# A change to a kernel

A Trainium2 kernel in raw Bass. Each change is traced through the code before it is run; then its result is given, and at the end why.

## The inputs

From the reference program:

~~~python
D_MODEL = 1024
BATCH = 1
SEQ = 512
DEPTH = 2
DEC_BATCH = 8
DEC_SEQ = 1
PAST_LEN = 512
PAGE_SIZE = 128
N_EVEN = (DEPTH + 1) // 2
N_ODD = DEPTH // 2
POOL_WIDTH = D_MODEL // 2
POOL_WINDOWS = (2, 4, 8, 16)
POOL_GROUP = POOL_WIDTH // len(POOL_WINDOWS)
POOL_BUF = max(POOL_WINDOWS) - 1
DIFF_HEADS = 4
DIFF_HALF = 64
DIFF_HEAD_DIM = 2 * DIFF_HALF
DIFF_WIDTH = DIFF_HEADS * DIFF_HEAD_DIM
Q_BLOCK = 128
EVEN_IN = POOL_WIDTH + 3 * DIFF_WIDTH
EVEN_MIX = POOL_WIDTH + DIFF_WIDTH
REL_BUCKETS = 32
REL_MAX_DIST = 128
GDN_HEADS = 8
GDN_DK = 128
GDN_DV = 128
GDN_CONV = 4
GDN_CHUNK = 64
GDN_QKV = GDN_HEADS * (2 * GDN_DK + GDN_DV)
ODD_IN = GDN_QKV + GDN_HEADS * GDN_DV + 2 * GDN_HEADS
D_FF = -(-8 * D_MODEL // (3 * 256)) * 256
EPS = 1e-6
kernel_name = 'hybrid_pool_diffattn_gdn_decode_step'
~~~

The reference program's inputs, by name, type and shape:

~~~text
x_prompt: float32 [1, 512, 1024]
x_sample: float32 [8, 1, 1024]
cache_k: float32 [40, 1, 128, 4, 128]
cache_v: float32 [40, 1, 128, 4, 128]
page_table: int32 [8, 4]
state_pool: float32 [1, 8, 15, 512]
state_conv: float32 [1, 8, 3, 3072]
state_delta: float32 [1, 8, 8, 128, 128]
norm_mix: float32 [2, 1024]
norm_ffn: float32 [2, 1024]
norm_final: float32 [1024]
rel_bias: float32 [32, 4]
w_in_even: float32 [1, 1024, 2048]
pool_w: float32 [1, 4, 128, 128]
pool_scale: float32 [1, 512]
lambda_q1: float32 [1, 64]
lambda_k1: float32 [1, 64]
lambda_q2: float32 [1, 64]
lambda_k2: float32 [1, 64]
subln_w: float32 [1, 128]
w_out_even: float32 [1, 1024, 1024]
w_in_odd: float32 [1, 1024, 4112]
conv_w: float32 [1, 4, 3072]
a_log: float32 [1, 8]
dt_bias: float32 [1, 8]
o_norm: float32 [1, 128]
w_out_odd: float32 [1, 1024, 1024]
w_gate_up: float32 [2, 1024, 5632]
w_down: float32 [2, 2816, 1024]
~~~

## The kernel

This version passes the check below. Parts that the changes do not touch are left out, as marked.

~~~python
import concourse.bass as bass
from concourse import mybir
from contextlib import ExitStack
D, SEQ, NDEC, PAST, PAGE = 1024, 512, 8, 512, 128
T = SEQ + NDEC
CH = T // 2
KD = D // 128
H0, HALF = 4, 64
PW = (2, 4, 8, 16)
DFF = 2816
KF = DFF // 128
HG = 8
ORDER0 = (2, 4, 6, 3, 5, 7, 1, 0)
TILE0 = [2 * u + n for u in ORDER0 for n in range(2)]
GROUPS = TILE0[12:]
# ... lines 16 to 22 stand in the diff
LAM0 = 0.2
NEG = -1e30
# ... lines 25 to 30 left out
FIRST_UNIT, FIRST_TILE, WORDS = {}, {}, []
_u = _t = 0
for _n, _c, _j, _w in PHASES:
    FIRST_UNIT[_n], FIRST_TILE[_n] = _u, _t
    _u, _t = _u + _c, _t + _c * _j
# ... lines 36 to 48 stand in the diff
                 pool_w, pool_state, conv_state, delta_state, rel_tab, onehot, lam_vec, sel64, invcnt, masks,
# ... lines 50 to 52 left out
    MUL, ADD, SUB, MAX, MIN = ALU.mult, ALU.add, ALU.subtract, ALU.max, ALU.min
    ctx = ExitStack()
    with ctx:
        def sb(name, shape, dt=f32):
            return ctx.enter_context(nc.sbuf_tensor(name, shape, dt))
        def sem(name):
            return ctx.enter_context(nc.semaphore(name))
# ... lines 60 to 66 left out
        sq = sb("sq", [128, 2, T])
        ssq = sb("ssq", [128, T])
        par = sb("par", [128, P_N])
        ident = sb("ident", [128, 128])
# ... lines 71 to 77 stand in the diff
        P = ctx.enter_context(nc.psum_tensor("P", [128, 8, 512], f32))
        pm = [P[:, 2 * j:2 * j + 2, 0:CH] for j in range(2)]
        stat = P[:, 4:6, 0:CH]
        def carver():
            at = [0]
# ... lines 83 to 137 left out
        a2 = carver()
        qkvc = a2(6 * T).rearrange("p (s a t) -> p s a t", s=2, a=3)
        sz = a2(2 * T).rearrange("p (s t) -> p s t", s=2)
        oh1 = a2(2 * T).rearrange("p (s t) -> p s t", s=2)
# ... lines 142 to 145 left out
        rs2 = a2(2 * T).rearrange("p (s t) -> p s t", s=2)
        ors1 = a2(T)
        yn1 = a2(T)
# ... lines 149 to 151 left out
        tail = a2(24 * 11).rearrange("p (a t) -> p a t", t=11)
        cext = a2(24 * NDEC * 4).rearrange("p (a b t) -> p a b t", a=24, b=NDEC)
        cw = a2(96).rearrange("p (i a) -> p i a", i=4)
# ... lines 155 to 161 stand in the diff
        dS = a2(2 * 1024).rearrange("p (s n) -> p s n", s=2)
        um = a2(512)
        krow, urow = a2(128), a2(128)
        kpad, upadd = a2(64), a2(64)
        od, t8, qkp = a2(8), a2(8), a2(8)
        ud = upadd.rearrange("p (t x) -> p t x", t=2)[:, :, 0:4]
# ... lines 168 to 176 stand in the diff
            "p (k n) -> p k n", k=KD) for i in range(2))
# ... lines 178 to 195 left out
        outs, dve_step, pool_step, act_step = sem("outs"), sem("dve_step"), sem("pool_step"), sem("act_step")
# ... lines 197 to 207 left out
        d_ready, pool_ps, m_hi, m_lo = sem("d_ready"), sem("pool_ps"), sem("m_hi"), sem("m_lo")
        osq, ostat, oln, ors_ready, yn_ready, n_hi, n_lo = (sem("osq"), sem("ostat"), sem("oln"), sem("ors_ready"),
                                                            sem("yn_ready"), sem("n_hi"), sem("n_lo"))
        dsq, dstat, dln, drs_ready = sem("dsq"), sem("dstat"), sem("dln"), sem("drs_ready")
        dext = sem("dext")
        l1_in, l1_free, ab_split, ab_ps, ab_step, rows_ready, tok_ps, tok_done = (
            sem("l1_in"), sem("l1_free"), sem("ab_split"), sem("ab_ps"), sem("ab_step"), sem("rows_ready"),
            sem("tok_ps"), sem("tok_done"))
# ... lines 216 to 221 stand in the diff
            e = next(e for e, tiles in HEAD_TILES.items() if name in tiles)
            at = [i for i, t in enumerate(HEAD_TILES[e]) if t == name]
            h, i = divmod(n - 1, len(at))
            return head_done[e], len(HEAD_TILES[e]) * h + at[i] + 1
        st_in = [sem(f"st_in{i}") for i in range(2)]
        st_out = [sem(f"st_out{i}") for i in range(2)]
        dprep, kqs_ps, du, du_ps, krow_s, urow_s, um_s, outer_ps, sdec, snew, zsilu = (
            sem("dprep"), sem("kqs_ps"), sem("du"), sem("du_ps"), sem("krow_s"),
            sem("urow_s"), sem("um_s"), sem("outer_ps"), sem("sdec"), sem("snew"), sem("zsilu"))
        o1sq, o1stat, o1ln, o1rs, yo, yz, m1_hi, m1_lo = (sem("o1sq"), sem("o1stat"), sem("o1ln"), sem("o1rs"),
# ... lines 232 to 237 left out
        def paired(ap):
            return ap.rearrange("p (c n) -> p c n", c=2)
        @block.sync
        def _(sp):
# ... lines 242 to 352 left out
        def _(pool):
            steps = [0]
            def link(ins):
                steps[0] += 1
                ins.then_inc(pool_step, 1)
                pool.wait_ge(pool_step, steps[0])
# ... lines 359 to 361 left out
            nc.gpsimd.memset(ones[:, :], 1.0)
            nc.gpsimd.memset(onesD[:, :], 1.0 / D)
# ... lines 364 to 370 stand in the diff
            pool.nop().then_inc(consts, 1)
# ... lines 372 to 379 left out
            def sum_squares(b, n=KD):
                for k in range(n):
                    pool.wait_ge(sq_ready, KD * b + k + 1)
                    if k == 0:
                        pool.wait_ge(stat_ready, b)
                        ins = nc.gpsimd.tensor_copy(ssq[:, :], sq[:, 0, :])
                    else:
                        ins = nc.gpsimd.tensor_tensor(ssq[:, :], ssq[:, :], sq[:, k % 2, :], ADD)
# ... lines 388 to 394 left out
            for i, g in enumerate(GROUPS):
# ... lines 396 to 398 left out
                for l in range(g + 1):
                    s, lo = 1 << l, (2 << l) - 1
# ... lines 401 to 431 left out
            nc.gpsimd.memset(rows[0:40, :], 0.0)
            nc.gpsimd.memset(kpad, 0.0)
# ... lines 434 to 440 stand in the diff
                                      ).then_inc(tail_done, 1)
            def decode_conv(h, kinds):
# ... lines 443 to 447 left out
                for i in range(4):
                    wt = cw[:, i, a].unsqueeze(2).to_broadcast([128, n, NDEC])
                    link(nc.gpsimd.tensor_tensor(dst if i == 0 else ctmp[:, 0:n, :], cext[:, a, :, i], wt, MUL))
# ... lines 451 to 472 stand in the diff
                nc.gpsimd.tensor_tensor(yn1, yn1, sz[:, h % 2, :], MUL).then_inc(yz, 1)
            def gate_lo(h):
                pool.wait_ge(m1_hi, h + 1)
                nc.gpsimd.tensor_tensor(ml1[:, h, :], yn1, mh1[:, h, :], SUB).then_inc(m1_lo, 1)
            def two(ap):
                return ap.rearrange("p (t x) -> p t x", t=2)
# ... lines 479 to 491 stand in the diff
                return msk[:, i, :].unsqueeze(1).to_broadcast([128, 4, 128])
# ... lines 493 to 513 stand in the diff
                nc.gpsimd.tensor_tensor(q[:, 0:SEQ], q[:, 0:SEQ], gamB, MUL).then_inc(S["qd"], 1)
                if n >= 0:
# ... lines 516 to 536 stand in the diff
            ffn_up(1)
            sum_squares(4, KD - 1)
        @block.scalar
        def _(act):
            def split_hi(u, j, words):
                act.wait_ge(w_in[j], 16)
                nc.scalar.activation(wh[:, j, 0:words], stage[:, j, 0:words], ACT.Copy, scale=WS).then_inc(hi_ready, 1)
# ... lines 544 to 555 left out
            def norm_tile(b, k, name):
                act.wait_ge(pm_free, FIRST_TILE[name] + k + 1)
                if b < 4:
                    nc.scalar.activation(zh[:, k, :], hT[:, k, :], ACT.Copy,
                                         scale=par[:, NORM[b] + k:NORM[b] + k + 1]).then_inc(z_hi, 1)
# ... lines 561 to 625 left out
            def head_factor(h):
                act.wait_ge(ostat, h + 1)
                nc.scalar.activation(ors[h % 2], P[:, 3 if h < 3 else 4, :], ACT.Ln, bias=epsc[:, 1:2]).then_inc(oln, 1)
                act.wait_ge(oln, h + 1)
                nc.scalar.activation(ors[h % 2], ors[h % 2], ACT.Exp, scale=-0.5).then_inc(ors_ready, 1)
# ... lines 631 to 648 left out
            for s in range(16):
# ... lines 650 to 676 left out
                if s == 9:
# ... lines 678 to 680 left out
                    for g in range(NPG):
                        ins = nc.scalar.activation(
# ... lines 683 to 727 left out
            nc.scalar.activation(wabh.rearrange("p k n -> p (k n)"), wabf, ACT.Copy, scale=WS).then_inc(ab_split, 1)
            nc.scalar.activation(gate[0:8, 2:3], gate[0:8, 0:1], ACT.Exp).then_inc(ab_step, 1)
            act.wait_ge(ab_step, 2)
            nc.scalar.activation(rowt[32:40, 1, :], rowt[32:40, 0, :], ACT.Exp, scale=-1.0)
# ... lines 732 to 755 stand in the diff
            def head_square(h):
# ... lines 757 to 760 left out
                nc.scalar.activation(ssq[:, :], oh1[:, h % 2, :], ACT.Square).then_inc(o1sq, 1)
            def head_factor(h):
# ... lines 763 to 769 stand in the diff
                act.wait_ge(yz, h + 1)
                nc.scalar.activation(mh1[:, h, :], yn1, ACT.Copy).then_inc(m1_hi, 1)
            next_split("in1", 0, 0)
# ... lines 773 to 780 stand in the diff
            def evac(dst, bank, ready, name, h):
                act.wait_ge(*G(ready, h + 1))
                nc.scalar.activation(dst, P[:, bank, :], ACT.Copy).then_inc(S[name], 1)
            for h in range(HG):
                p, n = h + 1, h - 1
# ... lines 786 to 817 stand in the diff
                    act.wait_ge(*G("x_ps", 3 * h + l + 1))
                    nc.scalar.activation(dt2_x, P[:, 5, :], ACT.Copy).then_inc(S["x"], 1)
                    if l == 0:
# ... lines 821 to 823 left out
                        nc.scalar.activation(krow[0:36, :], P[0:36, 4, 32:160], ACT.Copy).then_inc(krow_s, 1)
                    if l == 1:
                        act.wait_ge(du_ps, h + 1)
                        nc.scalar.activation(urow[0:36, :], P[0:36, 4, 160:288], ACT.Copy).then_inc(urow_s, 1)
                if p < HG:
                    next_split("in1", p, 0)
                evac(kbg_w, 4, "w_ps", "w", h)
                if p < HG:
# ... lines 832 to 844 stand in the diff
# ... lines 845 to 866 left out
        def _(dve):
            steps = [0]
            def link(ins):
                steps[0] += 1
                ins.then_inc(dve_step, 1)
                dve.wait_ge(dve_step, steps[0])
# ... lines 873 to 894 left out
            for k in range(2, KD):
                dve.wait_ge(sq_ready, k + 1)
                ins = nc.vector.tensor_tensor(ssq[:, :], ssq[:, :], sq8[:, k, :], ADD)
# ... lines 898 to 1087 left out
            def leave(h, kind):
                t = FIRST_TILE["in1"] + 4 * h + kind
                acc = pm[kind % 2] if h == 0 else pm[0]
                dve.wait_ge(mm_done, t + 1)
                if kind == 3:
                    if h >= 2:
                        dve.wait_ge(yz, h - 1)
                    dst = sz[:, h % 2, :]
                else:
                    e = 3 * h + kind
                    if e >= 2:
                        dve.wait_ge(tail_done, e - 1)
                    dst = pre[:, e % 2, 3:3 + T]
                nc.vector.tensor_tensor(paired(dst), acc, paired(rstd[:, :]), MUL).then_inc(pm_free, 1)
# ... lines 1102 to 1113 left out
            def convolve(h, kind, i):
                a, e = 8 * kind + h, 3 * h + kind
                x, c = pre[:, e % 2, :], qkvc[:, h % 2, kind, 0:SEQ]
                if i == 0:
                    dve.wait_ge(pm_free, FIRST_TILE["in1"] + 4 * h + kind + 1)
                    ins = nc.vector.tensor_scalar(c, x[:, 0:SEQ], cw[:, 0, a:a + 1], None, MUL)
                else:
                    dve.wait_ge(conv_done, 4 * e + i)
                    ins = nc.vector.scalar_tensor_tensor(out=c, in0=x[:, i:i + SEQ], scalar=cw[:, i, a:a + 1], in1=c,
                                                         op0=MUL, op1=ADD)
                ins.then_inc(conv_done, 1)
# ... lines 1125 to 1140 left out
            def split_quarter(u, j, c):
                q = slice(c * UQ, (c + 1) * UQ)
                dve.wait_ge(hi_ready, u + 1)
                ins = nc.vector.scalar_tensor_tensor(out=wl[:, j, q], in0=stage[:, j, q], scalar=WS,
                                                     in1=wh[:, j, q], op0=MUL, op1=SUB)
                if c == 3:
                    ins.then_inc(lo_ready, 1)
            def four(ap):
                return ap.rearrange("p (c n) -> p c n", c=4)
            def mask(i):
                return msk[:, i, :].unsqueeze(1).to_broadcast([128, 4, 128])
            def add(dst, bank, src, ready, name, count, op=ADD):
                dve.wait_ge(*G(ready, count))
                if op == ADD:
                    nc.vector.tensor_tensor(dst, P[:, bank, :], src, ADD).then_inc(S[name], 1)
                else:
                    nc.vector.tensor_tensor(dst, src, P[:, bank, :], SUB).then_inc(S[name], 1)
# ... lines 1158 to 1183 left out
            def decode_state(h):
                dve.wait_ge(outer_ps, h + 1)
# ... lines 1186 to 1272 stand in the diff
                        nc.vector.tensor_copy(dst, P[:, 3, cc]).then_inc(S["s"], 1)
                    else:
                        dve.wait_ge(*G("s", 4 * h + c))
                        nc.vector.scalar_tensor_tensor(out=dst, in0=sping[:, (c - 1) % 2, :],
                                                       scalar=gamB[:, c * 128 + 127:c * 128 + 128], in1=P[:, 3, cc],
                                                       op0=MUL, op1=ADD).then_inc(S["s"], 1)
                    if p < HG:
# ... lines 1280 to 1285 stand in the diff
            name = "dn1"
# ... lines 1287 to 1308 left out
        def _(pe):
# ... lines 1310 to 1505 left out
                def ready(k):
                    if k < 4:
                        pe.wait_ge(m_lo, GROUPS.index(k) + 1)
                    else:
                        pe.wait_ge(n_lo, 5 if k == 7 else 4)
# ... lines 1511 to 1592 left out
            for k in range(KD):
                for w, x in ((wabh, zh), (wabh, zl), (wabl, zh)):
                    for c in range(2):
                        mm = nc.tensor.matmul(P[0:40, 4 + c, 0:CH], w[:, k, :], x[:, k, c * CH:(c + 1) * CH],
                                              start=(k == 0 and w is wabh and x is zh),
# ... lines 1598 to 1613 stand in the diff
                mm.then_inc(o1stat, 1)
            def project_part(h, part):
                kind, k = divmod(part, KD)
                u, n = 2 * h + kind // 2, kind % 2
                if k == 0:
                    pe.wait_ge(hi_ready, FIRST_UNIT["in1"] + u + 1)
                    pe.wait_ge(lo_ready, FIRST_UNIT["in1"] + u + 1)
# ... lines 1621 to 1628 left out
            def chunks(bank, lhs, rhs, name):
                for c in range(4):
                    cc = slice(c * 128, (c + 1) * 128)
                    mm = nc.tensor.matmul(P[:, bank, cc], lhs[:, cc], rhs[:, cc], start=True, stop=True)
                mm.then_inc(S[name], 1)
            def turn(bank, src, name):
                for c in range(4):
                    cc = slice(c * 128, (c + 1) * 128)
                    mm = nc.tensor.transpose(P[:, bank, cc], src[:, cc], ident[:, :])
                mm.then_inc(S[name], 1)
# ... lines 1639 to 1646 stand in the diff
                                         ident[0:40, 0:40])
            mm.then_inc(tok_ps, 1)
            def output_part(k):
                if k == 0:
                    pe.wait_ge(hi_ready, FIRST_UNIT["out1"] + 1)
                    pe.wait_ge(lo_ready, FIRST_UNIT["out1"] + 1)
# ... lines 1653 to 1657 left out
            for h in range(HG):
                q, k, v = (qkvc[:, h % 2, i, 0:SEQ] for i in range(3))
                done, calls = [0], [0]
                def fill(n):
                    first = 28 if h == HG - 1 else 0
                    last = 28 if h == HG - 2 else 32
                    for part in range(first + done[0], min(first + done[0] + n, last)):
                        project_part(min(h + 1, HG - 1), part)
                        done[0] += 1
                    if h == HG - 1 and done[0] >= 4:
                        calls[0] += 1
                        if calls[0] in OUT1_CALLS:
                            output_part(OUT1_CALLS.index(calls[0]))
                ready(h, "selb")
# ... lines 1672 to 1721 stand in the diff
                    nc.tensor.matmul(P[:, 4, 2 * b:2 * b + 2], dS[:, h % 2, b * 128:(b + 1) * 128],
                                     qkvc[:, h % 2, 0:2, SEQ + b], start=True, stop=True)
                nc.tensor.matmul(P[:, 4, 16:24], ones[:, :], qkp, start=True, stop=True)
                nc.tensor.transpose(P[0:36, 4, 32:160], kpad[:, 0:36], ident[:, :]).then_inc(kqs_ps, 1)
                ready(h, "bv")
                for l in range(3):
                    src = yb if l % 2 == 0 else ya
                    pe.wait_ge(*G("xt", 4 * h + l + 1))
# ... lines 1730 to 1736 stand in the diff
                            mm = nc.tensor.matmul(P[:, 2 + c, :], krow[32 * c:32 * c + 4, :],
# ... lines 1738 to 1753 left out
                for c in range(4):
                    cc = slice(c * 128, (c + 1) * 128)
# ... lines 1756 to 1758 left out
                    if c > 0:
                        pe.wait_ge(*G("s", 4 * h + c))
                        nc.tensor.matmul(P[:, 2, cc], kbg_w[:, cc], s_prev, start=True, stop=True
                                         ).then_inc(S["ws_ps"], 1)
# ... lines 1763 to 1774 stand in the diff
                fill(4)
# ... lines 1776 to 1778 left out
            phase_in_two("out1", mh1, ml1, HG - 1, len(OUT1_CALLS), out1_mid, lambda k: pe.wait_ge(m1_lo, k + 1))
# ... lines 1780 to 1795 left out
NORM = (P_MIX, P_FFN, P_MIX + 8, P_FFN + 8)
def kernel(**inputs):
# ... lines 1798 to 1806 left out
    def rows(v):
# ... lines 1808 to 1878 left out
~~~

## The check

Each version is built for the chip and then run in the instruction-level simulator with its race detector on. The run must end, and the outputs must be finite and agree with the reference within bounds. A version can fail by a data race, a semaphore race, a deadlock, NaN or inf, wrong values, a read of memory that it has not written, or a refusal by the build. The simulator fills memory that was never written with NaN and refuses most reads of bytes that still belong to an earlier tile.

## Change 1, to the kernel above

~~~diff
--- before.py
+++ after.py
@@ -16,7 +16,7 @@
 TILE_AT = {0: 6, 1: 7, 2: 8, 4: 9, 5: 10, 6: 11, 8: 12, 9: 13, 10: 14, 12: 15}
 SPLIT_AT = {0: 4, 2: 5, 5: 6, 8: 7, 10: 8, 13: 9}
 POOL_AT = (11, 13, 14, 15)
-OUT1_CALLS = (4, 5, 8, 10, 12, 15, 16)
+OUT1_CALLS = (2, 3, 4, 5, 8, 10, 12)
 NPG = PAST // PAGE
 WS = 64.0
 EPS = 1e-6
@@ -36,13 +36,13 @@
     WORDS += [_w] * _c
 UNITS = _u
 HEAD_TILES = {
-    "pe": ["gb_ps", "qk_ps", "kk_ps", "tk_ps", "n_ps", "tkb_ps", "d2_ps", "dt2_ps", "d4_ps", "dt4_ps", "y2_ps", "tv_ps",
-           "d8_ps", "y3_ps", "y4_ps"] + ["x_ps", "z_ps", "v_ps"] * 3 + ["w_ps", "u_ps", "ds_ps"] +
+    "pe": ["gb_ps", "kk_ps", "qk_ps", "n_ps", "tk_ps", "tkb_ps", "d2_ps", "dt2_ps", "d4_ps", "dt4_ps", "y2_ps",
+           "d8_ps", "y3_ps", "tv_ps", "y4_ps"] + ["x_ps", "z_ps", "v_ps"] * 3 + ["w_ps", "u_ps", "ds_ps"] +
           ["ws_ps", "ds_ps"] * 3 + ["o_ps"],
-    "act": ["gam", "gd", "et", "kd4", "nf", "kd", "d2", "d4", "dt4", "bv", "d8", "x", "x", "x", "w", "o"],
-    "dve": ["ex", "bd", "kb", "nt", "dt", "at", "d", "y1", "dt2", "kp", "y2", "y3", "xt"] + ["z", "xt"] * 3 +
+    "act": ["gam", "gd", "et", "kd4", "nf", "kd", "d2", "d4", "dt4", "d8", "bv", "x", "x", "x", "w", "o"],
+    "dve": ["ex", "bd", "kb", "nt", "dt", "d", "at", "y1", "dt2", "kp", "y2", "y3", "xt"] + ["z", "xt"] * 3 +
            ["u", "s"] * 4,
-    "pool": ["selb", "ets", "eti", "kbg", "om", "om", "om", "qd"],
+    "pool": ["selb", "kbg", "om", "om", "om", "qd"],
 }
 P_MIX, P_FFN, P_FIN, P_POOL, P_SUB, P_ONORM, P_N = 0, 16, 32, 40, 44, 45, 46
 def hybrid_trunk(nc, xT, w_in0, w_out0, w_gu, w_dn, w_in1, w_out1, params, convw, wab, gates, cache_k, cache_v, pages,
@@ -71,7 +71,7 @@
         ones = sb("ones", [128, 128])
         onesD = sb("onesD", [128, 128])
         onesH = sb("onesH", [128, 128])
-        epsc = sb("epsc", [128, 3])
+        epsc = sb("epsc", [128, 4])
         pt = sb("pt", [1, NDEC * NPG], i32)
         ARENA = 30936
         arena = sb("arena", [128, ARENA])
@@ -155,7 +155,11 @@
         msk = a2(6 * 128).rearrange("p (m n) -> p m n", m=6)
         rows = a2(T)
         tokm = a2(4 * 40).rearrange("p (c n) -> p c n", c=4)
-        selb = a2(2 * 2 * 128).rearrange("p (s m n) -> p s m n", s=2, m=2)
+        selb = a2(2 * 128).rearrange("p (m n) -> p m n", m=2)
+        sel3 = a2(2 * 128, mybir.dt.bfloat16).rearrange("p (s n) -> p s n", s=2)
+        g3, b3 = (a2(T, mybir.dt.bfloat16) for _ in range(2))
+        pick3 = a2(8)
+        qq = [sq[:, 0, :], rs2[:, 0, :]]
         gD, bD = (a2(64).rearrange("p (h b) -> p h b", h=HG) for _ in range(2))
         gate = a2(8)
         d4, kd4 = a2(4), a2(4)
@@ -168,9 +172,12 @@
         kd2 = kpad.rearrange("p (t x) -> p t x", t=2)[:, :, 0:4]
         pick = a2(4)
         ctmp = a2(24).rearrange("p (a b) -> p a b", a=3)
-        (et, ets_nf_u, gamB, kbg_w, nt_z, At, dd, ddt, off1, off2, off3, d2_8, dt2_x, ya, yb, Kd, Kp, bV) = (
+        (et, nf_u, gamB, kbg_w, nt_z, At, dd, ddt, off1, off2, off3, d2_8, dt2_x, ya, yb, Kd, Kp, bV) = (
             rest[:, i * 512:(i + 1) * 512] for i in range(18))
         offs = (off1, off2, off3)
+        bf40 = [ya[:, 0:260].bitcast(mybir.dt.bfloat16), yb[:, 0:260].bitcast(mybir.dt.bfloat16),
+                bV[:, 0:260].bitcast(mybir.dt.bfloat16)]
+        left = oh1[:, 1, :]
         rowt = rest[:, 0:4 * T].rearrange("p (s t) -> p s t", s=4)
         wabf = rest[:, 4 * T:4 * T + 320]
         wabh, wabl = (rest[:, 4 * T + 320 + 160 * i:4 * T + 480 + 160 * i].bitcast(f16).rearrange(
@@ -216,6 +223,7 @@
         conv_done, tail_done, convd_done, csilu = (sem("conv_done"), sem("tail_done"), sem("convd_done"),
                                                    sem("csilu"))
         nsq, nstat, nln, nrs, nq = sem("nsq"), sem("nstat"), sem("nln"), sem("nrs"), sem("nq")
+        nqq, o1sum, rows3 = sem("nqq"), sem("o1sum"), sem("rows3")
         head_done = {e: sem(f"head_{e}") for e in HEAD_TILES}
         S = {n: head_done[e] for e, tiles in HEAD_TILES.items() for n in tiles}
         def G(name, n):
@@ -364,7 +372,8 @@
             nc.gpsimd.memset(onesH[:, :], 1.0 / 128)
             nc.gpsimd.memset(epsc[:, 0:1], EPS * WS * WS)
             nc.gpsimd.memset(epsc[:, 1:2], EPS)
-            nc.gpsimd.memset(epsc[:, 2:3], EPS * 128)
+            nc.gpsimd.memset(epsc[:, 2:3], EPS)
+            nc.gpsimd.memset(epsc[:, 3:4], EPS * EPS * 128)
             nc.gpsimd.memset(upad[:, :, 0:16], 0.0)
             nc.gpsimd.memset(qk2, 0.0)
             link(nc.gpsimd.memset(sel, 0.0))
@@ -434,7 +443,13 @@
             nc.gpsimd.memset(upadd, 0.0)
             link(nc.gpsimd.tensor_tensor(pick[0:36, :], ident[0:36, 0:4], ident[0:36, 32:36], ADD))
             nc.gpsimd.memset(pre[:, :, 0:3], 0.0).then_inc(l1_free, 1)
+            nc.gpsimd.memset(g3[0:72, :], 0.0)
+            nc.gpsimd.memset(b3[0:72, :], 0.0)
             pool.wait_ge(l1_in, 16 * 5)
+            nc.gpsimd.tensor_scalar(msk[:, 1, :], msk[:, 0, :], 1.0, -NEG, SUB, MUL)
+            nc.gpsimd.tensor_tensor(msk[:, 2, :], msk[:, 2, :], ident[:, :], SUB)
+            link(nc.gpsimd.tensor_tensor(pick3[0:72, :], ident[0:72, 0:8], ident[0:72, 32:40], ADD))
+            link(nc.gpsimd.tensor_tensor(pick3[0:72, :], pick3[0:72, :], ident[0:72, 64:72], ADD))
             def tail_of(h, kind):
                 pool.wait_ge(pm_free, FIRST_TILE["in1"] + 4 * h + kind + 1)
                 nc.gpsimd.tensor_copy(tail[:, 8 * kind + h, :], pre[:, (3 * h + kind) % 2, SEQ:SEQ + 11]
@@ -451,22 +466,32 @@
                     if i > 0:
                         link(nc.gpsimd.tensor_tensor(dst, dst, ctmp[:, 0:n, :], ADD))
                 pool.nop().then_inc(convd_done, 1)
-            def square(h, kind):
-                pool.wait_ge(csilu, 3 * h + kind + 1)
+            def square_q(h):
+                pool.wait_ge(csilu, 3 * h + 1)
+                if h >= 2:
+                    pool.wait_ge(o1sum, h - 1)
+                x = qkvc[:, h % 2, 0, :]
+                nc.gpsimd.tensor_tensor(qq[h % 2], x, x, MUL).then_inc(nqq, 1)
+            def square_k(h):
+                pool.wait_ge(csilu, 3 * h + 2)
                 if h >= 1:
-                    pool.wait_ge(nstat, 2 * h)
-                x = qkvc[:, h % 2, kind, :]
-                nc.gpsimd.tensor_tensor(sq[:, kind, :], x, x, MUL).then_inc(nsq, 1)
-            def normalize(h, kind):
-                pool.wait_ge(nrs, 2 * h + kind + 1)
-                x = qkvc[:, h % 2, kind, :]
-                nc.gpsimd.tensor_tensor(x, x, rs2[:, kind, :], MUL).then_inc(nq, 1)
+                    pool.wait_ge(nstat, h)
+                x = qkvc[:, h % 2, 1, :]
+                nc.gpsimd.tensor_tensor(sq[:, 1, :], x, x, MUL).then_inc(nsq, 1)
+            def normalize_k(h):
+                pool.wait_ge(nrs, h + 1)
+                x = qkvc[:, h % 2, 1, :]
+                nc.gpsimd.tensor_tensor(x, x, rs2[:, 1, :], MUL).then_inc(nq, 1)
             def select_head(h):
-                if h >= 2:
-                    pool.wait_ge(*G("gb_ps", h - 1))
-                nc.gpsimd.tensor_copy(selb[0:40, h % 2, 0, :], ident[0:40, h:h + 1].to_broadcast([40, 128]))
-                nc.gpsimd.tensor_copy(selb[0:40, h % 2, 1, :], ident[0:40, 32 + h:33 + h].to_broadcast([40, 128])
-                                      ).then_inc(S["selb"], 1)
+                if h == 0:
+                    nc.gpsimd.tensor_copy(selb[0:40, 0, :], ident[0:40, 0:1].to_broadcast([40, 128]))
+                    nc.gpsimd.tensor_copy(selb[0:40, 1, :], ident[0:40, 32:33].to_broadcast([40, 128])
+                                          ).then_inc(S["selb"], 1)
+                else:
+                    if h >= 3:
+                        pool.wait_ge(*G("gb_ps", h - 1))
+                    nc.gpsimd.tensor_copy(sel3[0:72, h % 2, :], pick3[0:72, h:h + 1].to_broadcast([72, 128])
+                                          ).then_inc(S["selb"], 1)
             def gate_out(h):
                 pool.wait_ge(yo, h + 1)
                 pool.wait_ge(zsilu, h + 1)
@@ -479,13 +504,12 @@
             tail_of(0, 0)
             tail_of(0, 1)
             decode_conv(0, (0, 1))
-            square(0, 0)
-            square(0, 1)
+            square_k(0)
+            square_q(0)
             tail_of(0, 2)
             decode_conv(0, (2,))
             select_head(0)
-            normalize(0, 0)
-            normalize(0, 1)
+            normalize_k(0)
             def four(ap):
                 return ap.rearrange("p (c n) -> p c n", c=4)
             def mask(i):
@@ -493,21 +517,17 @@
             for h in range(HG):
                 p, n = h + 1, h - 1
                 q, k = qkvc[:, h % 2, 0, :], qkvc[:, h % 2, 1, :]
-                pool.wait_ge(nq, 2 * h + 2)
+                pool.wait_ge(nq, h + 1)
                 if h >= 1:
                     pool.wait_ge(kqs_ps, h)
                 nc.gpsimd.tensor_copy(kd2, two(k[:, SEQ:]))
                 nc.gpsimd.tensor_tensor(qkp, q[:, SEQ:], k[:, SEQ:], MUL).then_inc(dprep, 1)
-                pool.wait_ge(*G("et", h + 1))
-                nc.gpsimd.tensor_tensor(four(ets_nf_u), four(et), mask(1), MUL).then_inc(S["ets"], 1)
-                pool.wait_ge(*G("ets", h + 1))
-                nc.gpsimd.tensor_tensor(four(et), four(et), mask(0), MUL).then_inc(S["eti"], 1)
                 pool.wait_ge(*G("gam", h + 1))
                 pool.wait_ge(*G("kk_ps", h + 1))
                 nc.gpsimd.tensor_tensor(kbg_w, kbg_w, gamB, MUL).then_inc(S["kbg"], 1)
                 pool.wait_ge(*G("nf", h + 1))
                 for l in range(3):
-                    nc.gpsimd.tensor_tensor(four(offs[l]), four(ets_nf_u), mask(3 + l), MUL).then_inc(S["om"], 1)
+                    nc.gpsimd.tensor_tensor(four(offs[l]), four(nf_u), mask(3 + l), MUL).then_inc(S["om"], 1)
                 if n >= 0:
                     gate_out(n)
                 pool.wait_ge(*G("qk_ps", h + 1))
@@ -516,21 +536,20 @@
                     gate_lo(n)
                 if p < HG:
                     tail_of(p, 0)
-                    tail_of(p, 1)
                 pool.wait_ge(kqs_ps, h + 1)
                 pool.wait_ge(*G("gd", h + 1))
                 v = dS[:, h % 2, :].rearrange("p (b n) -> p b n", b=NDEC)
                 nc.gpsimd.tensor_tensor(v, v, gD[:, h, :].unsqueeze(2).to_broadcast([128, NDEC, 128]), MUL
                                         ).then_inc(sdec, 1)
                 if p < HG:
+                    select_head(p)
+                    tail_of(p, 1)
                     decode_conv(p, (0, 1))
-                    select_head(p)
                     tail_of(p, 2)
-                    square(p, 0)
-                    square(p, 1)
+                    square_k(p)
+                    square_q(p)
                     decode_conv(p, (2,))
-                    normalize(p, 0)
-                    normalize(p, 1)
+                    normalize_k(p)
             gate_out(HG - 1)
             gate_lo(HG - 1)
             sum_squares(3)
@@ -732,24 +751,23 @@
             nc.scalar.activation(rowt[0:8, 1, :], rowt[0:8, 1, :], ACT.Exp).then_inc(ab_step, 1)
             act.wait_ge(ab_step, 3)
             nc.scalar.activation(rowt[0:8, 1, :], rowt[0:8, 1, :], ACT.Ln, bias=ones[0:8, 0:1]).then_inc(ab_step, 1)
-            def norm_l2(h, kind):
-                m = 2 * h + kind
-                act.wait_ge(nstat, m + 1)
+            def norm_l2(h):
+                act.wait_ge(nstat, h + 1)
                 if h >= 1:
-                    act.wait_ge(nq, m - 1)
-                nc.scalar.activation(paired(rs2[:, kind, :]), stat, ACT.Ln, scale=128.0 if kind == 0 else 1.0,
-                                     bias=epsc[:, 2:3] if kind == 0 else epsc[:, 1:2]).then_inc(nln, 1)
-                act.wait_ge(nln, m + 1)
-                nc.scalar.activation(rs2[:, kind, :], rs2[:, kind, :], ACT.Exp, scale=-0.5).then_inc(nrs, 1)
+                    act.wait_ge(nq, h)
+                nc.scalar.activation(paired(rs2[:, 1, :]), stat, ACT.Ln, bias=epsc[:, 2:3]).then_inc(nln, 1)
+                act.wait_ge(nln, h + 1)
+                nc.scalar.activation(rs2[:, 1, :], rs2[:, 1, :], ACT.Exp, scale=-0.5).then_inc(nrs, 1)
             def silu_qk(h):
                 act.wait_ge(convd_done, 2 * h + 1)
                 for kind in range(2):
                     act.wait_ge(conv_done, 12 * h + 4 * kind + 4)
                     x = qkvc[:, h % 2, kind, :]
                     nc.scalar.activation(x, x, ACT.Silu).then_inc(csilu, 1)
-            def silu_vz(h):
+            def silu_z(h):
                 act.wait_ge(pm_free, FIRST_TILE["in1"] + 4 * h + 4)
                 nc.scalar.activation(sz[:, h % 2, :], sz[:, h % 2, :], ACT.Silu).then_inc(zsilu, 1)
+            def silu_v(h):
                 act.wait_ge(convd_done, 2 * h + 2)
                 act.wait_ge(conv_done, 12 * h + 12)
                 nc.scalar.activation(qkvc[:, h % 2, 2, :], qkvc[:, h % 2, 2, :], ACT.Silu).then_inc(csilu, 1)
@@ -763,7 +781,7 @@
                 act.wait_ge(o1stat, h + 1)
                 if h >= 1:
                     act.wait_ge(yo, h)
-                nc.scalar.activation(paired(ors1), stat, ACT.Ln, bias=epsc[:, 1:2]).then_inc(o1ln, 1)
+                nc.scalar.activation(paired(ors1), stat, ACT.Ln, bias=epsc[:, 3:4]).then_inc(o1ln, 1)
                 act.wait_ge(o1ln, h + 1)
                 nc.scalar.activation(ors1, ors1, ACT.Exp, scale=-0.5).then_inc(o1rs, 1)
             def head_hi(h):
@@ -773,8 +791,7 @@
             act.preload_act_table(ACT.Silu)
             silu_qk(0)
             act.preload_act_table_set("natural_log_exp_and_others")
-            norm_l2(0, 0)
-            norm_l2(0, 1)
+            norm_l2(0)
             act.wait_ge(tok_ps, 1)
             nc.scalar.activation(tokm, P[:, 6, 0:160].rearrange("p (c n) -> p c n", c=4), ACT.Copy
                                  ).then_inc(tok_done, 1)
@@ -786,32 +803,32 @@
                 act.wait_ge(*G("gb_ps", h + 1))
                 nc.scalar.activation(gamB, P[:, 2, :], ACT.Exp).then_inc(S["gam"], 1)
                 nc.scalar.activation(gD[:, h, :], P[:, 7, 0:8], ACT.Exp).then_inc(S["gd"], 1)
-                if n >= 0:
-                    head_factor(n)
                 act.wait_ge(*G("ex", h + 1))
                 nc.scalar.activation(et, et, ACT.Exp).then_inc(S["et"], 1)
                 nc.scalar.activation(kd4, d4, ACT.Exp).then_inc(S["kd4"], 1)
-                act.preload_act_table(ACT.Silu)
                 next_split("in1", h, 1)
-                silu_vz(h)
-                act.wait_ge(*G("d", h + 1))
-                evac(ets_nf_u, 6, "n_ps", "nf", h)
+                if n >= 0:
+                    head_factor(n)
+                evac(nf_u, 3, "n_ps", "nf", h)
                 act.wait_ge(*G("tk_ps", h + 1))
                 act.wait_ge(*G("kd4", h + 1))
                 for c in range(4):
-                    ins = nc.scalar.activation(Kd[:, c * 128:(c + 1) * 128], P[:, 7, c * 128:(c + 1) * 128], ACT.Copy,
+                    ins = nc.scalar.activation(Kd[:, c * 128:(c + 1) * 128], P[:, 5, c * 128:(c + 1) * 128], ACT.Copy,
                                                scale=kd4[:, c:c + 1])
                 ins.then_inc(S["kd"], 1)
                 evac(d2_8, 2, "d2_ps", "d2", h)
-                evac(dd, 6, "d4_ps", "d4", h)
+                act.preload_act_table(ACT.Silu)
+                silu_z(h)
+                evac(dd, 3, "d4_ps", "d4", h)
                 act.wait_ge(*G("y1", h + 1))
                 evac(ddt, 7, "dt4_ps", "dt4", h)
+                silu_v(h)
+                evac(d2_8, 6, "d8_ps", "d8", h)
                 act.wait_ge(*G("tv_ps", h + 1))
                 for c in range(4):
                     ins = nc.scalar.activation(bV[:, c * 128:(c + 1) * 128], P[:, 5, c * 128:(c + 1) * 128], ACT.Copy,
                                                scale=tokm[:, c, 32 + h:33 + h])
                 ins.then_inc(S["bv"], 1)
-                evac(d2_8, 3, "d8_ps", "d8", h)
                 if n >= 0:
                     head_hi(n)
                 for l in range(3):
@@ -832,13 +849,11 @@
                     silu_qk(p)
                 act.preload_act_table_set("natural_log_exp_and_others")
                 if p < HG:
-                    norm_l2(p, 0)
+                    norm_l2(p)
                 act.wait_ge(*G("o_ps", h + 1))
                 if h >= 2:
                     act.wait_ge(yo, h - 1)
                 nc.scalar.activation(oh1[:, h % 2, 0:SEQ], P[:, 7, :], ACT.Copy).then_inc(S["o"], 1)
-                if p < HG:
-                    norm_l2(p, 1)
                 head_square(h)
             head_factor(HG - 1)
             head_hi(HG - 1)
@@ -1186,87 +1201,110 @@
                 dve.wait_ge(sdec, h + 1)
                 v = dS[:, h % 2, :].rearrange("p (c n) -> p c n", c=2)
                 nc.vector.tensor_tensor(v, P[:, 2:4, :], v, ADD).then_inc(snew, 1)
+            def add_query(h):
+                dve.wait_ge(o1sq, h + 1)
+                dve.wait_ge(nqq, h + 1)
+                nc.vector.scalar_tensor_tensor(out=ssq[:, :], in0=qq[h % 2], scalar=EPS * 128 * 128, in1=ssq[:, :],
+                                               op0=MUL, op1=ADD).then_inc(o1sum, 1)
+            def gate_pieces():
+                hi, mid, lo = (t[0:40, :] for t in bf40)
+                rest40 = left[0:40, :]
+                link(nc.vector.tensor_copy(hi, rows[0:40, :]))
+                link(nc.vector.tensor_tensor(rest40, rows[0:40, :], hi, SUB))
+                link(nc.vector.tensor_copy(mid, rest40))
+                link(nc.vector.tensor_tensor(rest40, rest40, mid, SUB))
+                link(nc.vector.tensor_copy(lo, rest40))
+                for i, t in enumerate((hi, mid, lo)):
+                    nc.vector.tensor_copy(g3[32 * i:32 * i + 8, :], t[0:8, :])
+                    ins = nc.vector.tensor_copy(b3[32 * i:32 * i + 8, :], t[32:40, :])
+                ins.then_inc(rows3, 1)
+            gate_pieces()
             dve.wait_ge(tok_done, 1)
             for h in range(HG):
                 p, n = h + 1, h - 1
                 k = qkvc[:, h % 2, 1, 0:SEQ]
+                if n >= 0:
+                    add_query(n)
                 dve.wait_ge(*G("gd", h + 1))
                 for c in range(4):
-                    nc.vector.tensor_scalar(et[:, c * 128:(c + 1) * 128], P[:, 2, c * 128:(c + 1) * 128],
-                                            tokm[:, c, h:h + 1], 0.0, SUB, MIN)
+                    nc.vector.scalar_tensor_tensor(out=et[:, c * 128:(c + 1) * 128], in0=P[:, 2, c * 128:(c + 1) * 128],
+                                                   scalar=tokm[:, c, h:h + 1], in1=msk[:, 1, :], op0=SUB, op1=MIN)
                 nc.vector.tensor_tensor(d4, P[:, 2, :].rearrange("p (c n) -> p c n", c=4)[:, :, 127],
                                         tokm[:, :, h], SUB).then_inc(S["ex"], 1)
                 nc.vector.tensor_copy(bD[:, h, :], P[:, 7, 8:16]).then_inc(S["bd"], 1)
-                dve.wait_ge(nq, 2 * h + 2)
+                dve.wait_ge(nq, h + 1)
                 nc.vector.tensor_tensor(kbg_w, P[:, 3, :], k, MUL).then_inc(S["kb"], 1)
-                for i in range(4):
-                    convolve(h, 2, i)
-                dve.wait_ge(*G("ets", h + 1))
+                dve.wait_ge(*G("et", h + 1))
                 dve.wait_ge(*G("kk_ps", h + 1))
-                nc.vector.tensor_tensor(nt_z, P[:, 4, :], ets_nf_u, MUL).then_inc(S["nt"], 1)
+                nc.vector.tensor_tensor(nt_z, P[:, 6, :], et, MUL).then_inc(S["nt"], 1)
                 dve.wait_ge(*G("nt", h + 1))
                 nc.vector.tensor_tensor(four(ddt), four(nt_z), mask(2), MUL).then_inc(S["dt"], 1)
-                dve.wait_ge(*G("eti", h + 1))
+                dve.wait_ge(*G("n_ps", h + 1))
+                nc.vector.tensor_tensor(four(dd), four(P[:, 3, :]), mask(2), MUL).then_inc(S["d"], 1)
                 dve.wait_ge(*G("qk_ps", h + 1))
-                nc.vector.tensor_tensor(At, P[:, 5, :], et, MUL).then_inc(S["at"], 1)
-                dve.wait_ge(*G("n_ps", h + 1))
-                nc.vector.tensor_tensor(four(dd), four(P[:, 6, :]), mask(2), MUL).then_inc(S["d"], 1)
-                if p < HG:
-                    leave(p, 0)
-                else:
-                    leave(h, 3)
+                nc.vector.tensor_tensor(At, P[:, 7, :], et, MUL).then_inc(S["at"], 1)
                 dve.wait_ge(*G("dt", h + 1))
                 nc.vector.scalar_tensor_tensor(out=four(ya), in0=four(ddt), scalar=-1.0,
                                                in1=ident[:, :].unsqueeze(1).to_broadcast([128, 4, 128]),
                                                op0=MUL, op1=ADD).then_inc(S["y1"], 1)
                 if n >= 0:
                     head_scale(n)
+                convolve(h, 2, 0)
+                convolve(h, 2, 1)
+                dve.wait_ge(*G("dt2_ps", h + 1))
+                nc.vector.tensor_copy(dt2_x, P[:, 6, :]).then_inc(S["dt2"], 1)
+                dve.wait_ge(*G("tkb_ps", h + 1))
+                nc.vector.tensor_copy(Kp, P[:, 4, :]).then_inc(S["kp"], 1)
+                if p < HG:
+                    leave(p, 0)
+                else:
+                    leave(h, 3)
+                convolve(h, 2, 2)
+                convolve(h, 2, 3)
+                dve.wait_ge(*G("y1", h + 1))
+                add(yb, 2, ya, "y2_ps", "y2", h + 1)
+                for c in range(4):
+                    split_quarter(FIRST_UNIT["in1"] + 2 * h + 3, 1, c)
+                dve.wait_ge(*G("y2", h + 1))
+                add(ya, 4, yb, "y3_ps", "y3", h + 1)
                 if p < HG:
                     convolve(p, 0, 0)
                     convolve(p, 0, 1)
-                dve.wait_ge(*G("dt2_ps", h + 1))
-                nc.vector.tensor_copy(dt2_x, P[:, 3, :]).then_inc(S["dt2"], 1)
-                dve.wait_ge(*G("tkb_ps", h + 1))
-                nc.vector.tensor_copy(Kp, P[:, 4, :]).then_inc(S["kp"], 1)
-                for c in range(4):
-                    split_quarter(FIRST_UNIT["in1"] + 2 * h + 3, 1, c)
-                dve.wait_ge(*G("y1", h + 1))
-                add(yb, 2, ya, "y2_ps", "y2", h + 1)
+                dve.wait_ge(*G("y3", h + 1))
+                add(yb, 3, ya, "y4_ps", "xt", h + 1)
                 if p < HG:
                     convolve(p, 0, 2)
                     convolve(p, 0, 3)
-                dve.wait_ge(*G("y2", h + 1))
-                add(ya, 4, yb, "y3_ps", "y3", h + 1)
-                dve.wait_ge(*G("y3", h + 1))
-                if p < HG:
-                    leave(p, 1)
-                    convolve(p, 1, 0)
-                add(yb, 6, ya, "y4_ps", "xt", h + 1)
-                if p < HG:
-                    for i in range(1, 4):
-                        convolve(p, 1, i)
                 for l in range(3):
                     src, dst = (yb, ya) if l % 2 == 0 else (ya, yb)
                     dve.wait_ge(*G("z_ps", 3 * h + l + 1))
                     nc.vector.tensor_copy(nt_z, P[:, 7, :]).then_inc(S["z"], 1)
-                    if p < HG and l == 2:
-                        leave(p, 2)
+                    if p < HG and l == 0:
+                        leave(p, 1)
                     dve.wait_ge(*G("xt", 4 * h + l + 1))
                     add(dst, 6, src, "v_ps", "xt", 3 * h + l + 1, SUB)
                     if l == 0:
                         decode_update(h)
+                        if p < HG:
+                            convolve(p, 1, 0)
                     elif l == 1:
                         decode_rows(h)
+                        if p < HG:
+                            convolve(p, 1, 1)
+                            convolve(p, 1, 2)
                     else:
                         decode_state(h)
+                        if p < HG:
+                            convolve(p, 1, 3)
+                            leave(p, 2)
                 dve.wait_ge(*G("u_ps", h + 1))
-                nc.vector.tensor_copy(ets_nf_u, P[:, 5, :]).then_inc(S["u"], 1)
+                nc.vector.tensor_copy(nf_u, P[:, 5, :]).then_inc(S["u"], 1)
                 for c in range(4):
                     cc = slice(c * 128, (c + 1) * 128)
                     if c > 0:
                         dve.wait_ge(*G("ws_ps", 3 * h + c))
                         dve.wait_ge(*G("u", 4 * h + c))
-                        nc.vector.tensor_tensor(ets_nf_u[:, cc], ets_nf_u[:, cc], P[:, 2, cc], SUB).then_inc(S["u"], 1)
+                        nc.vector.tensor_tensor(nf_u[:, cc], nf_u[:, cc], P[:, 2, cc], SUB).then_inc(S["u"], 1)
                     dve.wait_ge(*G("ds_ps", 4 * h + c + 1))
                     dst = sall[:, h, :] if c == 3 else sping[:, c % 2, :]
                     if c == 0:
@@ -1280,6 +1318,7 @@
                         split_quarter(FIRST_UNIT["in1"] + 2 * p + 2, 0, c)
                 if p < HG - 1:
                     leave(p, 3)
+            add_query(HG - 1)
             head_scale(HG - 1)
             project_out("out1", 3)
             ffn_up(1, 3)
@@ -1598,16 +1637,14 @@
                                               stop=(k == KD - 1 and w is wabl))
             mm.then_inc(ab_ps, 1)
             unit("in1", 0, 1, zh, zl)
-            def stat_l2(h, kind):
-                pe.wait_ge(nsq, 2 * h + kind + 1)
-                if kind == 1:
-                    pe.wait_ge(nln, 2 * h + 1)
+            def stat_l2(h):
+                pe.wait_ge(nsq, h + 1)
                 for c in range(2):
-                    mm = nc.tensor.matmul(stat[:, c, :], ones[:, :], sq[:, kind, c * CH:(c + 1) * CH],
+                    mm = nc.tensor.matmul(stat[:, c, :], ones[:, :], sq[:, 1, c * CH:(c + 1) * CH],
                                           start=True, stop=True)
                 mm.then_inc(nstat, 1)
             def stat_head(h):
-                pe.wait_ge(o1sq, h + 1)
+                pe.wait_ge(o1sum, h + 1)
                 for c in range(2):
                     mm = nc.tensor.matmul(stat[:, c, :], onesH[:, :], ssq[:, c * CH:(c + 1) * CH],
                                           start=True, stop=True)
@@ -1639,8 +1676,7 @@
             def ready(h, *names):
                 for n in names:
                     pe.wait_ge(*G(n, h + 1))
-            stat_l2(0, 0)
-            stat_l2(0, 1)
+            stat_l2(0)
             pe.wait_ge(rows_ready, 1)
             for c in range(4):
                 mm = nc.tensor.transpose(P[:, 6, 40 * c:40 * c + 40], rows[0:40, c * 128:(c + 1) * 128],
@@ -1672,50 +1708,59 @@
                 if h >= 1:
                     pe.wait_ge(*G("s", 4 * h))
                     ready(h - 1, "o")
-                nc.tensor.matmul(P[:, 2, :], selb[0:40, h % 2, 0, :], rows[0:40, 0:SEQ], start=True, stop=True)
-                nc.tensor.matmul(P[:, 3, :], selb[0:40, h % 2, 1, :], rows[0:40, 0:SEQ], start=True, stop=True)
-                nc.tensor.matmul(P[:, 7, 0:8], selb[0:40, h % 2, 0, :], rows[0:40, SEQ:], start=True, stop=True)
-                nc.tensor.matmul(P[:, 7, 8:16], selb[0:40, h % 2, 1, :], rows[0:40, SEQ:], start=True, stop=True
-                                 ).then_inc(S["gb_ps"], 1)
+                if h == 0:
+                    for m in range(2):
+                        nc.tensor.matmul(P[:, 2 + m, :], selb[0:40, m, :], rows[0:40, 0:SEQ], start=True, stop=True)
+                    for m in range(2):
+                        mm = nc.tensor.matmul(P[:, 7, 8 * m:8 * m + 8], selb[0:40, m, :], rows[0:40, SEQ:],
+                                              start=True, stop=True)
+                else:
+                    if h == 1:
+                        pe.wait_ge(rows3, 1)
+                    for m, t in enumerate((g3, b3)):
+                        nc.tensor.matmul(P[:, 2 + m, :], sel3[0:72, h % 2, :], t[0:72, 0:SEQ], start=True, stop=True)
+                    for m, t in enumerate((g3, b3)):
+                        mm = nc.tensor.matmul(P[:, 7, 8 * m:8 * m + 8], sel3[0:72, h % 2, :], t[0:72, SEQ:],
+                                              start=True, stop=True)
+                mm.then_inc(S["gb_ps"], 1)
+                fill(3)
+                pe.wait_ge(nq, h + 1)
+                ready(h, "kb")
+                chunks(6, k, kbg_w, "kk_ps")
+                ready(h, "gd", "bd")
+                chunks(7, k, q, "qk_ps")
+                fill(2)
                 if h >= 1:
-                    pe.wait_ge(nln, 2 * h + 2)
+                    pe.wait_ge(nln, h + 1)
                     stat_head(h - 1)
-                fill(2)
-                pe.wait_ge(nq, 2 * h + 2)
+                ready(h, "nt")
+                turn(3, nt_z, "n_ps")
+                fill(3)
                 if h >= 1:
                     pe.wait_ge(o1ln, h)
-                chunks(5, k, q, "qk_ps")
-                ready(h, "kb")
-                chunks(4, k, kbg_w, "kk_ps")
-                ready(h, "gd", "bd")
-                turn(7, k, "tk_ps")
-                fill(3)
-                ready(h, "nt")
-                turn(6, nt_z, "n_ps")
-                fill(2)
+                else:
+                    pe.wait_ge(nln, 1)
+                turn(5, k, "tk_ps")
                 ready(h, "kbg")
                 turn(4, kbg_w, "tkb_ps")
-                fill(1)
                 ready(h, "d", "dt", "gam")
                 chunks(2, ddt, dd, "d2_ps")
-                chunks(3, dd, ddt, "dt2_ps")
+                chunks(6, dd, ddt, "dt2_ps")
                 fill(3)
-                ready(h, "d2", "dt2", "nf", "kd")
-                chunks(6, dt2_x, d2_8, "d4_ps")
+                ready(h, "d2", "dt2", "nf", "at")
+                chunks(3, dt2_x, d2_8, "d4_ps")
                 chunks(7, d2_8, dt2_x, "dt4_ps")
                 ready(h, "y1")
                 chunks(2, d2_8, ya, "y2_ps")
-                ready(h, "at")
+                fill(3)
+                ready(h, "d4", "dt4", "y2", "kp", "kd")
+                chunks(6, ddt, dd, "d8_ps")
+                chunks(4, dd, yb, "y3_ps")
                 pe.wait_ge(csilu, 3 * h + 3)
                 turn(5, v, "tv_ps")
-                fill(3)
-                ready(h, "d4", "dt4", "y2", "kp")
-                chunks(3, ddt, dd, "d8_ps")
-                chunks(4, dd, yb, "y3_ps")
                 fill(2)
                 ready(h, "d8", "y3")
-                chunks(6, d2_8, ya, "y4_ps")
-                fill(3)
+                chunks(3, d2_8, ya, "y4_ps")
                 pe.wait_ge(st_in[h % 2], 16 * (h // 2 + 1))
                 pe.wait_ge(dprep, h + 1)
                 for b in range(NDEC):
@@ -1730,7 +1775,7 @@
                     turn(5, src, "x_ps")
                     pe.wait_ge(*G("om", 3 * h + l + 1))
                     chunks(7, offs[l], src, "z_ps")
-                    fill(1)
+                    fill(2 if l != 1 else 1)
                     if l == 2:
                         pe.wait_ge(um_s, h + 1)
                         for c in range(2):
@@ -1763,12 +1808,14 @@
                         nc.tensor.matmul(P[:, 7, cc], s_prev, q[:, cc], start=True, stop=False)
                     if c == 1:
                         fill(1)
-                    elif c > 1 and h + 1 < HG:
-                        stat_l2(h + 1, c - 2)
+                    elif c == 2 and h + 1 < HG:
+                        stat_l2(h + 1)
+                    elif c == 3:
+                        fill(1)
                     pe.wait_ge(*G("u", 4 * h + c + 1))
-                    nc.tensor.matmul(P[:, 3, cc], Kd[:, cc], ets_nf_u[:, cc], start=True, stop=True
+                    nc.tensor.matmul(P[:, 3, cc], Kd[:, cc], nf_u[:, cc], start=True, stop=True
                                      ).then_inc(S["ds_ps"], 1)
-                    mm = nc.tensor.matmul(P[:, 7, cc], ets_nf_u[:, cc], At[:, cc], start=(c == 0), stop=True)
+                    mm = nc.tensor.matmul(P[:, 7, cc], nf_u[:, cc], At[:, cc], start=(c == 0), stop=True)
                     if c == 0:
                         fill(1)
                 mm.then_inc(S["o_ps"], 1)
~~~

### Trace

1. Hunks in order.
- `OUT1_CALLS` becomes (2, 3, 4, 5, 8, 10, 12).
- `HEAD_TILES` is reordered, and `ets` and `eti` leave the Pool list.
- `epsc` gains a fourth column.
- `selb` loses its slots; `sel3`, `g3`, `b3`, `pick3`, `qq`, `bf40` and `left` appear, with semaphores `nqq`, `o1sum`, `rows3`.
- Pool: new memsets, masks 1 and 2 rewritten, `square_q`/`square_k`, `normalize_k`, the two mask multiplies removed, tails reordered.
- ACT: one `norm_l2` per head, `silu_vz` split in two, evacuations on other banks, the wait on `d` removed.
- DVE: `add_query`, `gate_pieces`, min with mask 1, `leave` and `convolve` moved.
- PE: banks reassigned (kk 6, qk 7, n 3, tk 5, dt2 6, d4 3, d8 6, y4 3), fills moved, one `stat_l2`.

2. Does each engine increment in the order its list gives?
- PE code: gb, kk, qk, n, tk, tkb, d2, dt2, d4, dt4, y2, d8, y3, tv, y4. The list agrees.
- ACT: gam, gd, et, kd4, nf, kd, d2, d4, dt4, d8, bv. It agrees.
- DVE: ex, bd, kb, nt, dt, d, at, y1, dt2, kp, y2, y3, xt. It agrees.
- Pool: selb, kbg, three om, qd. It agrees, because `select_head(p)` comes after qd of head h.

3. Selector slots. Head 0 uses `selb`, head 1 uses `sel3` slot 1, head 2 slot 0. At head 3, slot 1 is rewritten after `G("gb_ps", 2)`, which counts head 1's matmuls. The guard `h >= 3` is therefore sufficient.

4. `g3` and `b3`. Pool zeroes rows 0:72 and DVE fills rows 0:8, 32:40 and 64:72. The DVE copies carry no direct wait on the memsets. `leave(0, 2)` waits for `tail_done` 1, which Pool issues after the memsets and after two `link` waits. The call site of `leave(0, 2)` is left out, so this stays open. PE waits for `rows3` at head 1, and the later heads follow it. The K=72 operands are both bf16 starting at partition 0, and the unnamed partitions are zero, so the operands are finite.

5. Statistics banks 4 and 5.
- `stat_l2(h+1)` at c == 2 follows the wait u >= 4h+2, so DVE's copy of bank 5 is over.
- `stat_head(h-1)` waits `nln` h+1, so ACT has read the previous sums.
- tk into bank 5 waits `o1ln` h, or `nln` 1 at head 0, and tkb into bank 4 comes after it. These close.

6. Bank 6. kk waits `kb`, which follows `tok_done` at head 0 and the previous head's last v read on DVE. dt2 waits `d`, which follows DVE's `nt` read. d8 comes after the `dt2` wait. v_ps follows y4's `d8` wait. Each write is ordered after its reader.

7. Bank 7. qk waits `gd` and `bd`; dt4 waits `at`, the DVE read of qk. Closed.

8. Bank 3. `turn(3, nt_z, "n_ps")` comes after `kb`, the last read of the beta broadcast. d4 into bank 3 waits `d` and `nf`, so both readers are over before the write. The two readers still have to be compared with each other.
- ACT: `evac(nf_u, 3, "n_ps", "nf", h)`, whose only wait is `act.wait_ge(*G(ready, h + 1))`, that is n_ps.
- DVE: `dve.wait_ge(*G("n_ps", h + 1))`, then `four(P[:, 3, :])` is read into `dd`.

Both reads cover all 512 columns on 128 partitions.

9. Does anything order these two reads? The old text had `act.wait_ge(*G("d", h + 1))` directly before the evacuation; the diff deletes it. At head 0 ACT passes gam, gd, et, kd4, `next_split("in1", 0, 1)`, then n_ps. Its printed waits are on gb_ps and `ex`, which DVE increments before `d`. DVE does not wait on `nf` before `d`; its waits after `kb` are `et`, kk_ps, `nt`, n_ps.

At a middle head, h = 3, `head_factor(2)` waits `o1stat` 3, issued on PE before n_ps. That also precedes `d`. At h = 7 the picture repeats. The body of `next_split` is left out, but PE has nothing behind `d` before n_ps that it could signal.

So one increment releases both engines onto one bank in the same quadrants. The Trainium skill's PSUM page says two different engines on one bank and quadrant at once raise a collision, reads against reads included, with wrong data for the readers. Elsewhere the kernel keeps such reads apart: DVE waits `gd`, not gb_ps, before reading bank 2 behind ACT's gam. This is an unordered bank conflict in every head, from head 0.

10. Fills in heads 0 to 6. Before tk the new code gives 3 + 2 + 3 = 8 parts, enough for `leave(p, 0)`. Before the l loop there are 16, enough for `leave(p, 1)`. `leave(p, 2)` needs 24; the printed ones reach 21, and the rest lie in left-out lines. Not decided here.

11. Head 7 and `OUT1_CALLS`. `first` is 28. `fill(3)` does parts 28 to 30, with done = 3. `fill(2)` does part 31, done = 4, calls = 1. The `fill(3)` behind n_ps makes calls = 2, so `output_part(0)` runs there, before tk, tkb and dt2.

Where does the last gate tile stand then? `leave(7, 3)` reads `pm[0]`, banks 0 and 1, and now sits after the DVE waits for dt2_ps and tkb_ps. PE issues those after `output_part(0)`. In the old order call 4 came after dt2_ps, while `leave(h, 3)` needed nothing from PE later than n_ps.

12. Banks 2 to 7 are all used by head 7, so the output tile appears to need `pm[0]`. If `output_part` waits for `pm_free` of that tile, PE waits for DVE and DVE for PE: a deadlock. If it does not, it overwrites an unread tile. The deciding lines 1653 to 1657 are left out, so this is a second, later suspicion.

13. Remaining values. Mask 1 becomes (m-1)·1e30, which is 0 inside and -1e30 outside, so `min` then exp gives the masked factor. The diagonal left in `nt_z` is removed from `dd` and `ddt` by mask 2 minus identity. The query norm folds into the output norm through `epsc` column 3 (eps²·128) and the eps·128² term in `add_query`; scaling by 1/128 gives eps·128 per squared q, consistent. `square_q` for head 2 waits `o1sum` 1, so `sq[:, 0, :]` is free. `left` lies in `oh1` slot 1, first used by head 1.

14. Weighing. The bank 3 pair in step 9 rests on printed lines, is met at head 0, and lost its only ordering wait in this diff. The head 7 problem is met much later and rests partly on unseen lines; it would give a hang if the detector does not count reads against reads. The forecast is a PSUM bank conflict between ACT's `nf` read and DVE's `d` read, with a deadlock at head 7 as the runner-up.

Verdict before the run: it fails with a data race (chance of passing: 13 in 100).

### Result

The version failed with a data race.

~~~text
RaceCondition: Single-core race (core 0)
READ(arena) without proper synchronization with prior op WRITE(arena) which is DVE instruction #348, but this READ is only synchronized with DVE instructions through #347.
Prior Instruction I-4094 : DVE Reciprocal wait:S[dve_step]>=56 out=[dt.float32@arena_set+1014832:[[30936, 8], [1, 520]]] in=[dt.float32@arena_set+1004240:[[30936, 8], [1, 520]]]  update:S[rows_ready]++1
Current Instruction I-4097 : DVE TensorCopy out=[dt.bfloat16@arena_set+40848:[[61872, 40], [1, 520]]] in=[dt.float32@arena_set+24880:[[30936, 40], [1, 520]]]  update:S[dve_step]++1
  F
~~~

## Trying a fix

The prior operation is DVE instruction #348, the Reciprocal writing partitions 32 to 39 of `rows`. It increments `rows_ready`, not `dve_step`. The current TensorCopy is the first `link` of `gate_pieces()`; it reads `rows[0:40, :]` synchronized only through #347. The new call `gate_pieces()` stands before any DVE wait on `rows_ready`, so it set off the race. DVE must wait for `rows_ready` 1, as PE does; at the top of the helper this covers both reads of `rows`. Two other orderings are lost. Step 9's bank 3 reads need ACT behind `d`. By steps 11 and 12, `output_part(0)` likely needs `pm[0]`, while `leave(h, 3)` waits for later transposes. That leave belongs after `at`, since part 31 is issued before `n_ps`.

~~~diff
--- before.py
+++ after.py
@@ -810,4 +810,5 @@
                 if n >= 0:
                     head_factor(n)
+                act.wait_ge(*G("d", h + 1))
                 evac(nf_u, 3, "n_ps", "nf", h)
                 act.wait_ge(*G("tk_ps", h + 1))
@@ -1208,4 +1209,5 @@
                                                op0=MUL, op1=ADD).then_inc(o1sum, 1)
             def gate_pieces():
+                dve.wait_ge(rows_ready, 1)
                 hi, mid, lo = (t[0:40, :] for t in bf40)
                 rest40 = left[0:40, :]
@@ -1244,4 +1246,6 @@
                 dve.wait_ge(*G("qk_ps", h + 1))
                 nc.vector.tensor_tensor(At, P[:, 7, :], et, MUL).then_inc(S["at"], 1)
+                if p == HG:
+                    leave(h, 3)
                 dve.wait_ge(*G("dt", h + 1))
                 nc.vector.scalar_tensor_tensor(out=four(ya), in0=four(ddt), scalar=-1.0,
@@ -1258,6 +1262,4 @@
                 if p < HG:
                     leave(p, 0)
-                else:
-                    leave(h, 3)
                 convolve(h, 2, 2)
                 convolve(h, 2, 3)
~~~

The Reciprocal's own increment now precedes the first copy, and the later pieces are linked, so the reported race closes. The wait on `d` adds no cycle: DVE reaches `d` without `nf`. The early `leave(h, 3)` needs only part 31 and `yz` 6, both due before it. Scratch in `ya`, `yb`, `bV` and `oh1`, the memsets of `g3`, and numerical bounds could still hide a fault in left-out lines. A pass is somewhat likelier than a failure. Chance of passing: 64 in 100.

The patched version passed the check.

The pass confirms that the reported race is gone. The wait on `rows_ready` cures it and keeps the piecewise selection. "DVE must wait" is too strong: calling `gate_pieces()` behind `tok_done` would also order it. The `d` wait orders the two reads of bank 3; the earlier `leave(h, 3)` rests on left-out lines. No run tested these two hunks alone, and the patched version was not run on a chip.

## Why change 1 failed

The deciding rule comes from the message and the VectorE page: program order on DVE does not make a read-after-write safe. `link` makes DVE wait only after its own instruction.

In the earlier passing kernel, PE waited `rows_ready` before transposing `rows`, and DVE's head loop stood behind `tok_done`. The new call came before that wait.

On a chip this pair is likely harmless. The Reciprocal reads and writes from partition 32 and the copy from partition 0. By the VectorE page's model, if the copy is the next Vector instruction, the change of start quadrant holds it until earlier Vector instructions finish. If another DVE instruction stood between them, the copy could start from other state, but the page says one intervening op also removes the staleness. Not run.

The trace in hindsight. The outcome came by a wrong cause. Steps 8 and 9 decided it through bank 3, while the message names `rows` before the head loop. Step 4 followed `g3` and `b3` but never asked who finishes `rows` before the first copy.

Step 14 is false as a forecast: "a PSUM bank conflict between ACT's `nf` read and DVE's `d` read" is not what is met first; the `rows` race is.

The bank 3 pair itself stands on printed lines. The patched version orders it with `act.wait_ge(*G("d", h + 1))`, and its `leave(h, 3)` precedes the `dt2_ps` wait that step 11 names. The failing run stopped before either, and the passing run had both patched, so neither suspicion was tested alone. Steps 4, 10 and 12 rested partly on left-out lines.

To carry over. When a change puts a new reader ahead of an existing wait, find the semaphore that the buffer's last writer raises and check that the reader is ordered behind it, even if both run on VectorE.
